# A change to a kernel

A Trainium2 kernel in Tile for eight cores. Each change is traced through the code before it is run; then its result is given, and at the end why.

## The inputs

From the reference program:

~~~python
D_MODEL = 1024
BATCH = 1
SEQ = 1024
DEPTH = 1
HEAD_DIM = 64
SB_HEADS = 8
DIFF_HEADS = 4
SB_WIDTH = SB_HEADS * HEAD_DIM
DIFF_QK_WIDTH = DIFF_HEADS * 2 * HEAD_DIM
DIFF_V_WIDTH = DIFF_HEADS * 2 * HEAD_DIM
N_BRANCHES = 2
IN_WIDTH = 3 * SB_WIDTH + 2 * DIFF_QK_WIDTH + DIFF_V_WIDTH + N_BRANCHES * D_MODEL
D_FF = 4 * D_MODEL
BLOCK_Q = 128
ROPE_THETA = 10000.0
LN_EPS = 1e-5
RMS_EPS = 1e-5
DEEPNORM_ALPHA = (2.0 * DEPTH) ** 0.25
DEEPNORM_BETA = (8.0 * DEPTH) ** -0.25
kernel_name = "hybrid_stickbreak_diffattn_gated_deepnorm"
_drawn_inputs = setup_float32
def setup_float32(seed: int = 0) -> dict:
    key = jax.random.key(0)
    ks = jax.random.split(key, 17)
    f32 = jnp.float32
    def dense(k, shape, fan_in, gain=1.0):
        return jax.random.normal(k, shape, f32) * (fan_in ** -0.5) * gain
    x = jax.random.normal(ks[0], (BATCH, SEQ, D_MODEL), f32)
    w_in = dense(ks[1], (DEPTH, D_MODEL, IN_WIDTH), D_MODEL)
    col_gain = np.ones((IN_WIDTH,), np.float32)
    col_gain[2 * SB_WIDTH:3 * SB_WIDTH] = DEEPNORM_BETA
    v_b_start = 3 * SB_WIDTH + 2 * DIFF_QK_WIDTH
    col_gain[v_b_start:v_b_start + DIFF_V_WIDTH] = DEEPNORM_BETA
    w_in = w_in * jnp.asarray(col_gain)
    w_branch_a = dense(ks[2], (DEPTH, SB_WIDTH, D_MODEL), SB_WIDTH, DEEPNORM_BETA)
    w_branch_b = dense(ks[3], (DEPTH, DIFF_V_WIDTH, D_MODEL), DIFF_V_WIDTH, DEEPNORM_BETA)
    w_out = dense(ks[4], (DEPTH, D_MODEL, D_MODEL), D_MODEL, DEEPNORM_BETA)
    lambda_q1 = 0.1 * jax.random.normal(ks[5], (DEPTH, HEAD_DIM), f32)
    lambda_k1 = 0.1 * jax.random.normal(ks[6], (DEPTH, HEAD_DIM), f32)
    lambda_q2 = 0.1 * jax.random.normal(ks[7], (DEPTH, HEAD_DIM), f32)
    lambda_k2 = 0.1 * jax.random.normal(ks[8], (DEPTH, HEAD_DIM), f32)
    subln_gain = 1.0 + 0.02 * jax.random.normal(ks[9], (DEPTH, 2 * HEAD_DIM), f32)
    ln1_gain = 1.0 + 0.02 * jax.random.normal(ks[10], (DEPTH, D_MODEL), f32)
    ln1_bias = 0.02 * jax.random.normal(ks[11], (DEPTH, D_MODEL), f32)
    w_ff1 = dense(ks[12], (DEPTH, D_MODEL, D_FF), D_MODEL, DEEPNORM_BETA)
    w_ff2 = dense(ks[13], (DEPTH, D_FF, D_MODEL), D_FF, DEEPNORM_BETA)
    ln2_gain = 1.0 + 0.02 * jax.random.normal(ks[14], (DEPTH, D_MODEL), f32)
    ln2_bias = 0.02 * jax.random.normal(ks[15], (DEPTH, D_MODEL), f32)
    return {"x": x, "w_in": w_in, "w_branch_a": w_branch_a, "w_branch_b": w_branch_b, "w_out": w_out,
            "lambda_q1": lambda_q1, "lambda_k1": lambda_k1, "lambda_q2": lambda_q2, "lambda_k2": lambda_k2,
            "subln_gain": subln_gain, "ln1_gain": ln1_gain, "ln1_bias": ln1_bias,
            "w_ff1": w_ff1, "w_ff2": w_ff2, "ln2_gain": ln2_gain, "ln2_bias": ln2_bias}
def setup_float32(seed=0):
    import zlib
    import numpy as np
    out = dict(_drawn_inputs(seed))
    spreads = {}
    factors = {'lambda_q1': 200.0,
     'lambda_k1': 5.066,
     'lambda_q2': 7.383,
     'lambda_k2': 8.0,
     'subln_gain': 27.045,
     'ln1_gain': 8.082,
     'ln1_bias': 7.798,
     'ln2_gain': 23.935,
     'ln2_bias': 23.699,
     'w_branch_a': 2.901}
    for name, (base, spread) in spreads.items():
        noise = np.random.default_rng([zlib.crc32(name.encode()), seed]).standard_normal(out[name].shape)
        drawn = base * np.exp(spread * noise) if base else spread * noise
        out[name] = __import__('jax').numpy.asarray(drawn.astype(out[name].dtype))
    for name, factor in factors.items():
        out[name] = (out[name] * factor).astype(out[name].dtype)
    return out
def setup_inputs():
    return {k: jnp.asarray(v).astype(jnp.bfloat16) for k, v in setup_float32(0).items()}
~~~

## The kernel

This version passes the check below. Lines that stand in the diff are not repeated here, as marked.

~~~python
import math
import numpy as np
import ml_dtypes
from concourse import bass, mybir
_ALL = ("core_a", "core_b", "hbm")
BF = mybir.dt.bfloat16
F32 = mybir.dt.float32
ACT = mybir.ActivationFunctionType
ALU = mybir.AluOpType
AX = mybir.AxisListType
ALPHA = 2.0 ** 0.25
EPS = 1e-5
LAM_INIT = 0.8 - 0.6 * math.exp(0.0)
NEG = -1.0e30
def input_shard_spec():
    return {}
def _consts():
    i = np.arange(128)
    ident = np.eye(128)
    k, q = i[:, None], i[None, :]
    m_strict = np.where(k < q, 0.0, NEG)
    m_incl = np.where(k <= q, 0.0, NEG)
    ntri = np.where(k >= q, -1.0, 0.0)
    nstr = np.where(k < q, -1.0, 0.0)
    perm = np.zeros((128, 128))
    for h in (0, 64):
        for m in range(32):
            perm[h + m + 32, h + m] = -1.0
            perm[h + m, h + m + 32] = 1.0
    mats = np.stack([ident, m_strict, m_incl, ntri, nstr, perm], axis=1)
    inv = 10000.0 ** (-np.arange(0, 64, 2, dtype=np.float32) / np.float32(64))
    ang = np.arange(1024, dtype=np.float32)[None, :] * inv.astype(np.float32)[:, None]
    cos, sin = np.cos(ang), np.sin(ang)
    cs = np.stack([np.concatenate([cos, cos, cos, cos]), np.concatenate([sin, sin, sin, sin])], axis=1)
    cs[:64] *= 0.125
    return mats.astype(ml_dtypes.bfloat16), cs.astype(ml_dtypes.bfloat16)
class Tri:
    def __init__(self, tile):
        self.tile = tile
    def __getitem__(self, key):
        _, b, q = key
        at = 1024 * b - 64 * b * (b - 1) - 128 * b
        return self.tile[:, at + q.start:at + q.stop]
def kernel(tc, ins, outs):
    nc = tc.nc
    out = outs[0]
    groups = [list(range(8))]
    mats_np, cs_np = _consts()
    mats_d = nc.inline_tensor(mats_np, name="own_mats")
    cs_d = nc.inline_tensor(cs_np, name="own_cossin")
    x_d = ins["x"][0]
# ... lines 52 to 62 stand in the diff
        xrow = pers.tile([128, 1024], BF, name="xrow")
# ... lines 64 to 279 stand in the diff
            yn = p2.tile([128, 4, 128], BF, name="yn")
            ybT = p2.tile([128, 4, 128], BF, name="ybT")
            yaT = p2.tile([128, 4, 128], BF, name="yaT")
            nc.vector.scalar_tensor_tensor(out=y[:], in0=yd_recv[:, 1:8:2, :], scalar=nlam, in1=yd_recv[:, 0:8:2, :], op0=ALU.mult, op1=ALU.add)
            nc.vector.tensor_tensor(out=ysq[:], in0=y[:], in1=y[:], op=ALU.mult)
            nc.vector.tensor_reduce(out=st[:, 0:4], in_=ysq[:], axis=AX.X, op=ALU.add)
            nc.vector.tensor_scalar(out=st[:, 4:8], in0=st[:, 0:4], scalar1=1.0 / 128, scalar2=EPS, op0=ALU.mult, op1=ALU.add)
            nc.gpsimd.tensor_tensor(out=st[:, 8:12], in0=st[:, 4:8], in1=mhalf[:], op=ALU.pow)
            for hh in range(4):
                nc.vector.tensor_scalar(out=yn[:, hh, :], in0=y[:, hh, :], scalar1=st[:, 8 + hh:9 + hh], scalar2=None, op0=ALU.mult)
            tpb = ps2.tile([128, 8, 128], BF, tag="tp", bufs=2)
            for hh in range(4):
                nc.tensor.transpose(tpb[:, hh, :], yn[:, hh, :], ident)
            nc.vector.tensor_scalar(out=ybT[:], in0=tpb[:, 0:4, :], scalar1=sublg_f[:, 0:1], scalar2=1.0 - LAM_INIT, op0=ALU.mult, op1=ALU.mult)
            tpa = ps2.tile([128, 8, 128], BF, tag="tp", bufs=2)
            yar = ya_recv[:].rearrange("p r f -> p (r f)")
# ... lines 296 to 372 stand in the diff
            o_all = share.tile([128, 8, 1024], BF, name="o_all", offset=0)
            with tc.collective(replica_groups=groups, shared_outs=[o_all[:]], sems=1) as cc:
                inc = cc.remote_dma_broadcast_einops(o_all[:], o_mine[:], remote_sem=cc.sems[0], repeat="R p f -> S p R f")
                cc.wait_inc(cc.sems[0], inc, acquire=[o_all[:]])
            nc.sync.dma_start(out=out[0].rearrange("(r p) f -> p r f", p=128), in_=o_all[:])
~~~

## The check

Each version is built for the chip and then run in the instruction-level simulator with its race detector on. The run must end, and the outputs must be finite and agree with the reference within bounds. A version can fail by a data race, a semaphore race, a deadlock, NaN or inf, wrong values, a read of memory that it has not written, or a refusal by the build. The simulator fills memory that was never written with NaN and refuses most reads of bytes that still belong to an earlier tile. Tile gives a tile its slot at its first write; tiles of one tag take their slots in the order in which the code first writes them, while other ready work may be reordered; a deadlock over slots is found when the kernel is built.

## Change 1, to the kernel above

~~~diff
--- before.py
+++ after.py
@@ -52,11 +52,19 @@
     win_d = ins["w_in"][0]
     pid_s = nc.sync.partition_id()
     pid_a = nc.scalar.partition_id()
+    sync_dep = mybir.DependencyInfo(mybir.DependencyClass.Sync, mybir.DependencyReason.DATA)
     def kp(ap):
         return ap.rearrange("(t p) c -> p t c", p=128)
+    bulk = []
+    def load(out, in_):
+        d = nc.sync.dma_start(out=out, in_=in_)
+        if len(bulk) >= 3:
+            tc.add_manual_dep(d.ins, bulk[-3].ins.name, sync_dep, reason="pace")
+        bulk.append(d)
     with (
         tc.sbuf_pool(name="pers", bufs=1) as pers,
         tc.sbuf_pool(name="share", bufs=1) as share,
+        tc.sbuf_pool(name="late", bufs=1) as late,
     ):
         mats = pers.tile([128, 6, 128], BF, name="mats")
         ident = mats[:, 0, :]
@@ -64,216 +72,254 @@
         wbra = share.tile([128, 4, 1024], BF, name="wbra", offset=0)
         wbrb = share.tile([128, 4, 1024], BF, name="wbrb", offset=8192)
         wout = share.tile([128, 8, 1024], BF, name="wout", offset=16384)
-        wff1 = pers.tile([128, 8, 3072], BF, name="wff1")
-        wff2a = pers.tile([128, 8, 1024], BF, name="wff2a")
+        wff1 = pers.tile([128, 8, 4096], BF, name="wff1")
+        wff2a = pers.tile([128, 4, 1024], BF, name="wff2a")
         lnp = pers.tile([128, 4, 1024], BF, name="lnp")
+        lncol = pers.tile([128, 2, 8], BF, name="lncol")
+        lncol_f = pers.tile([128, 2, 8], F32, name="lncol_f")
         sublg = pers.tile([128, 1], BF, name="sublg")
         sublg_f = pers.tile([128, 1], F32, name="sublg_f")
         lam4 = pers.tile([128, 4, 64], BF, name="lam4")
         lamt = pers.tile([128, 8], F32, name="lamt")
         lamp = pers.tile([128, 2, 64], F32, name="lamp")
         mhalf = pers.tile([128, 4], F32, name="mhalf")
-        nc.vector.memset(mhalf[:], -0.5)
+        nc.gpsimd.memset(mhalf[:], -0.5)
         g_send = pers.tile([128, 8, 2, 128], BF, name="g_send")
         g_recv = pers.tile([128, 8, 2, 128], BF, name="g_recv")
         ya_send = pers.tile([128, 8, 64], BF, name="ya_send")
         ya_recv = pers.tile([128, 8, 64], BF, name="ya_recv")
         yd_send = pers.tile([128, 8, 128], BF, name="yd_send")
         yd_recv = pers.tile([128, 8, 128], BF, name="yd_recv")
-        with tc.sbuf_pool(name="ph1", bufs=1) as p1:
-            xT = p1.tile([128, 8, 1024], BF, name="xT")
+        xT = late.tile([128, 8, 1024], BF, name="xT", offset=0)
+        wG = late.tile([128, 8, 256], BF, name="wG", offset=16384)
+        coll_cm = tc.collective(replica_groups=groups, shared_outs=[g_recv[:], yd_recv[:], ya_recv[:]], sems=3)
+        coll = coll_cm.__enter__()
+        def a2a(n, dst, src, pat):
+            inc = coll.remote_dma_broadcast_einops(dst[:], src[:], remote_sem=coll.sems[n], rearrange=pat)
+            coll.wait_inc(coll.sems[n], inc, acquire=[dst[:]])
+        with (
+            tc.sbuf_pool(name="ph1", bufs=1) as p1,
+            tc.psum_pool(name="ps1", bufs=1) as ps1,
+        ):
             wA = p1.tile([128, 8, 256], BF, name="wA")
             wV = p1.tile([128, 8, 192], BF, name="wV")
-            wG = p1.tile([128, 8, 256], BF, name="wG")
             cs = p1.tile([128, 2, 1024], BF, name="cs")
-            sq = p1.tile([64, 1024], BF, name="sq")
-            sk = p1.tile([64, 1024], BF, name="sk")
-            skn = p1.tile([64, 1024], BF, name="skn")
+            sq2 = p1.tile([128, 1024], BF, name="sq2")
+            skA = p1.tile([128, 1024], BF, name="skA")
             dq = p1.tile([65, 1024], BF, name="dq")
             dk = p1.tile([65, 1024], BF, name="dk")
             draw = p1.tile([128, 1024], BF, name="draw")
-            dt1 = p1.tile([128, 1024], BF, name="dt1")
-            dt2 = p1.tile([128, 1024], BF, name="dt2")
-            sv = p1.tile([128, 8, 64], BF, name="sv")
-            dv = p1.tile([128, 8, 129], BF, name="dv")
-            negm = p1.tile([128, 8], F32, name="negm")
+            dt1 = p1.tile([128, 512], BF, name="dt1")
+            dt2 = p1.tile([128, 512], BF, name="dt2")
+            vv = p1.tile([128, 8, 193], BF, name="vv")
+            m2 = p1.tile([128, 2, 8], F32, name="m2")
             negmb = p1.tile([128, 8], BF, name="negmb")
             rl = p1.tile([128, 8], F32, name="rl")
             px_cm = tc.sbuf_pool(name="px", bufs=1)
             px = px_cm.__enter__()
             x_sb = px.tile([128, 8, 1024], BF, name="x_sb")
+            def wcol(pid, base, w):
+                return kp(win_d[:, bass.ds(pid * w + base, w)])
             nc.scalar.dma_start(out=mats[:], in_=mats_d[:])
             for i in range(8):
                 nc.sync.dma_start(out=x_sb[:, i, :], in_=x_d[i * 128:(i + 1) * 128, :])
-            wcol = lambda base, w: kp(win_d[:, bass.ds(pid_a * w + base, w)])
-            nc.scalar.dma_start(out=wA[:, :, 0:64], in_=wcol(0, 64))
-            nc.scalar.dma_start(out=wA[:, :, 64:128], in_=wcol(512, 64))
-            nc.scalar.dma_start(out=wA[:, :, 128:192], in_=wcol(1536, 64))
-            nc.scalar.dma_start(out=wA[:, :, 192:256], in_=wcol(2048, 64))
-            nc.scalar.dma_start(out=cs[:], in_=cs_d[:])
-            nc.sync.dma_start(out=wV[:, :, 0:64], in_=kp(win_d[:, bass.ds(pid_s * 64 + 1024, 64)]))
+            nc.scalar.dma_start(out=wA[:, :, 0:64], in_=wcol(pid_a, 0, 64))
+            nc.scalar.dma_start(out=wA[:, :, 64:128], in_=wcol(pid_a, 512, 64))
+            nc.scalar.dma_start(out=wA[:, :, 128:192], in_=wcol(pid_a, 1536, 64))
+            nc.scalar.dma_start(out=wA[:, :, 192:256], in_=wcol(pid_a, 2048, 64))
+            nc.sync.dma_start(out=cs[:], in_=cs_d[:])
+            nc.sync.dma_start(out=wV[:, :, 0:64], in_=wcol(pid_s, 1024, 64))
             nc.sync.dma_start(out=wV[:, :, 64:192], in_=kp(win_d[:, bass.ds((pid_s // 2) * 128 + 2560, 128)]))
-            nc.sync.dma_start(out=wG[:, :, 0:128], in_=kp(win_d[:, bass.ds(pid_s * 128 + 3072, 128)]))
-            nc.sync.dma_start(out=wG[:, :, 128:256], in_=kp(win_d[:, bass.ds(pid_s * 128 + 4096, 128)]))
+            nc.sync.dma_start(out=wG[:], in_=wcol(pid_s, 3072, 256))
             for n, nm in enumerate(("lambda_q1", "lambda_k1", "lambda_q2", "lambda_k2")):
                 nc.sync.dma_start(out=lam4[:, n, :], in_=ins[nm][0:1, :].broadcast_to([128, 64]))
             nc.sync.dma_start(out=sublg[:], in_=ins["subln_gain"].rearrange("o d -> d o"))
+            nc.sync.dma_start(out=lncol[:, 0, :], in_=ins["ln1_gain"][0].rearrange("(t p) -> p t", p=128))
+            nc.sync.dma_start(out=lncol[:, 1, :], in_=ins["ln1_bias"][0].rearrange("(t p) -> p t", p=128))
             nc.sync.dma_start(out=xrow[:], in_=x_d[bass.ds(pid_s * 128, 128), :])
-            nc.sync.dma_start(out=wbrb[:], in_=kp(ins["w_branch_b"][0]))
-            nc.sync.dma_start(out=wbra[:], in_=kp(ins["w_branch_a"][0]))
-            nc.sync.dma_start(out=wout[:], in_=kp(ins["w_out"][0]))
+            load(wbrb[:], kp(ins["w_branch_b"][0]))
+            load(wbra[:], kp(ins["w_branch_a"][0]))
+            wo = kp(ins["w_out"][0])
+            for c in range(2):
+                load(wout[:, 4 * c:4 * c + 4, :], wo[:, 4 * c:4 * c + 4, :])
+            w1 = kp(ins["w_ff1"][0])
+            for c in range(8):
+                load(wff1[:, :, c * 512:(c + 1) * 512], w1[:, :, c * 512:(c + 1) * 512])
             for n, nm in enumerate(("ln1_gain", "ln1_bias", "ln2_gain", "ln2_bias")):
-                nc.sync.dma_start(out=lnp[:, n, :], in_=ins[nm][0:1, :].broadcast_to([128, 1024]))
-            w1 = kp(ins["w_ff1"][0])
-            for c in range(3):
-                nc.sync.dma_start(out=wff1[:, :, c * 1024:(c + 1) * 1024], in_=w1[:, :, c * 1024:(c + 1) * 1024])
+                load(lnp[:, n, :], ins[nm][0:1, :].broadcast_to([128, 1024]))
             w2 = kp(ins["w_ff2"][0])
-            nc.sync.dma_start(out=wff2a[:], in_=w2[:, 0:8, :])
+            load(wff2a[:], w2[:, 0:4, :])
+            nc.gpsimd.memset(dk[64:65, :], 1.0)
+            nc.gpsimd.memset(vv[:, :, 192:193], 1.0)
+            def mm():
+                return ps1.tile([128, 512], F32, name="mm", tag="mm", bufs=6)
+            def xpose(i):
+                tp = ps1.tile([128, 8, 128], BF, name="tp", tag="mm", bufs=6)
+                for t in range(8):
+                    nc.tensor.transpose(tp[:, t, :], x_sb[:, i, t * 128:(t + 1) * 128], ident)
+                if i % 2 == 0:
+                    nc.vector.tensor_copy(out=xT[:, :, i * 128:(i + 1) * 128], in_=tp[:])
+                else:
+                    nc.scalar.copy(out=xT[:, :, i * 128:(i + 1) * 128], in_=tp[:])
+            def proj_s(h):
+                hs = slice(h * 512, (h + 1) * 512)
+                pa = mm()
+                for t in range(8):
+                    nc.tensor.matmul(pa[:], wA[:, t, 0:128], xT[:, t, hs], start=t == 0, stop=t == 7)
+                nc.scalar.activation(out=sq2[0:64, hs], in_=pa[0:64, :], func=ACT.Copy, scale=0.125)
+                nc.vector.tensor_copy(out=skA[0:64, hs], in_=pa[64:128, :])
+                nc.scalar.activation(out=sq2[64:128, hs], in_=pa[0:64, :], func=ACT.Copy, scale=0.125)
+                if h == 0:
+                    nc.vector.tensor_scalar(out=skA[64:128, 0:384], in0=pa[64:128, 128:512], scalar1=-1.0, scalar2=None, op0=ALU.mult)
+                else:
+                    nc.vector.tensor_scalar(out=skA[64:128, 384:896], in0=pa[64:128, :], scalar1=-1.0, scalar2=None, op0=ALU.mult)
+            def proj_d(h):
+                hs = slice(h * 512, (h + 1) * 512)
+                pd = mm()
+                for t in range(8):
+                    nc.tensor.matmul(pd[:], wA[:, t, 128:256], xT[:, t, hs], start=t == 0, stop=t == 7)
+                nc.scalar.copy(out=draw[:, hs], in_=pd[:])
+                pr = mm()
+                nc.tensor.matmul(pr[:], mats[:, 5, :], draw[:, hs], start=True, stop=True)
+                nc.vector.tensor_tensor(out=dt1[:], in0=draw[:, hs], in1=cs[:, 0, hs], op=ALU.mult)
+                nc.vector.tensor_tensor(out=dt2[:], in0=pr[:], in1=cs[:, 1, hs], op=ALU.mult)
+                nc.vector.tensor_tensor(out=dq[0:64, hs], in0=dt1[0:64, :], in1=dt2[0:64, :], op=ALU.add)
+                nc.vector.tensor_tensor(out=dk[0:64, hs], in0=dt1[64:128, :], in1=dt2[64:128, :], op=ALU.add)
+            for i in range(4):
+                xpose(i)
+            proj_s(0)
+            for i in range(4, 8):
+                xpose(i)
+            proj_s(1)
+            proj_d(0)
+            proj_d(1)
+            px_cm.__exit__(None, None, None)
+            p1b_cm = tc.sbuf_pool(name="p1b", bufs=1, reuse_waits="tile")
+            p1b = p1b_cm.__enter__()
+            sp, aT, pT = (Tri(p1b.tile([128, 4608], BF, name=nm)) for nm in ("sp", "aT", "pT"))
+            def cols(b, h):
+                return max(128 * b, 512 * h), 512 * (h + 1)
+            def pass_a(b, h):
+                lo, hi = cols(b, h)
+                n = hi - lo
+                diag = lo == 128 * b
+                z = mm()
+                nc.tensor.matmul(z[:, 0:n], skA[0:64, 128 * b:128 * b + 128], sq2[0:64, lo:hi], start=True, stop=not diag)
+                if diag:
+                    nc.tensor.matmul(z[:, 0:128], ident, mats[:, 1, :], start=False, stop=True)
+                nc.scalar.activation(out=sp[:, b, lo:hi], in_=z[:, 0:n], func=ACT.Softplus)
+            def pass_1(i, c):
+                n = min(512, 128 * (i + 1) - 512 * c)
+                last = 512 * c + n == 128 * (i + 1)
+                zz = mm()
+                nc.tensor.matmul(zz[:, 0:n], dq[0:64, i * 128:(i + 1) * 128], dk[0:64, 512 * c:512 * c + n], start=True, stop=not last)
+                if last:
+                    nc.tensor.matmul(zz[:, n - 128:n], mats[:, 2, :], ident, start=False, stop=True)
+                nc.vector.tensor_reduce(out=m2[:, c, i:i + 1], in_=zz[:, 0:n], axis=AX.X, op=ALU.max, negate=True)
+            def rowmax(h):
+                fs = slice(4 * h, 4 * h + 4)
+                if h == 0:
+                    nc.vector.tensor_copy(out=negmb[:, fs], in_=m2[:, 0, fs])
+                else:
+                    nc.vector.tensor_tensor(out=negmb[:, fs], in0=m2[:, 0, fs], in1=m2[:, 1, fs], op=ALU.min)
+                mr = mm()
+                for i in range(4):
+                    nc.tensor.matmul(mr[64:65, i * 128:(i + 1) * 128], negmb[:, 4 * h + i:4 * h + i + 1], ident, start=True, stop=True, tile_position=(0, 64))
+                nc.vector.tensor_copy(out=dq[64:65, h * 512:(h + 1) * 512], in_=mr[64:65, :])
+            def values(i):
+                pv = mm()
+                for t in range(8):
+                    nc.tensor.matmul(pv[:, 0:192], xT[:, t, i * 128:(i + 1) * 128], wV[:, t, :], start=t == 0, stop=t == 7)
+                nc.vector.tensor_copy(out=vv[:, i, 0:192], in_=pv[:, 0:192])
+            hi_steps = [(b, 1) for b in (7, 6, 5, 4, 3, 2, 1, 0)]
+            lo_steps = [(b, 0) for b in (3, 2, 1, 0)]
+            steps = hi_steps[:4] + [s for p in zip(hi_steps[4:], lo_steps) for s in p]
+            tiles = [(i, 0) for i in range(4)] + [(i, c) for i in range(4, 8) for c in range(2)]
+            for a, p in zip(steps, tiles):
+                pass_a(*a)
+                pass_1(*p)
+            for i in range(8):
+                values(i)
+                if i == 1:
+                    rowmax(0)
+                if i == 4:
+                    rowmax(1)
             nc.vector.tensor_tensor(out=lamp[:], in0=lam4[:, 0:4:2, :], in1=lam4[:, 1:4:2, :], op=ALU.mult)
             nc.vector.tensor_reduce(out=lamt[:, 0:2], in_=lamp[:], axis=AX.X, op=ALU.add)
+            nc.vector.tensor_copy(out=sublg_f[:], in_=sublg[:])
+            nc.vector.tensor_copy(out=lncol_f[:], in_=lncol[:])
+            P = [ps1.tile([128, 512], F32, name=f"P{h}") for h in range(2)]
+            def chain(b, h):
+                lo, hi = cols(b, h)
+                base = 512 * h
+                diag = lo == 128 * b
+                first = diag and hi - lo == 128
+                if diag:
+                    nc.tensor.matmul(P[h][:, lo - base:lo - base + 128], skA[0:64, 128 * b:128 * b + 128], sq2[0:64, lo:lo + 128], start=first, stop=False, skip_group_check=True)
+                nc.tensor.matmul(P[h][:, lo - base:512], mats[:, 3, :], sp[:, b, lo:hi], start=False, stop=True, skip_group_check=True)
+                nc.scalar.activation(out=aT[:, b, lo:hi], in_=P[h][:, lo - base:512], func=ACT.Exp)
+                if diag:
+                    nc.gpsimd.affine_select(out=aT[:, b, lo:lo + 128], in_=aT[:, b, lo:lo + 128], pattern=[[1, 128]], compare_op=ALU.is_gt, fill=0.0, base=0, channel_multiplier=-1)
+                if b > 0:
+                    nc.tensor.matmul(P[h][:, lo - base:512], mats[:, 4, :], sp[:, b, lo:hi], start=False, stop=False, skip_group_check=True)
+                    nc.tensor.matmul(P[h][:, lo - base:512], skA[:, 128 * b - 128:128 * b], sq2[:, lo:hi], start=False, stop=True, skip_group_check=True)
+            def pass_2(b, h):
+                lo, hi = cols(b, h)
+                n = hi - lo
+                diag = lo == 128 * b
+                z = mm()
+                nc.tensor.matmul(z[:, 0:n], dk[:, 128 * b:128 * b + 128], dq[:, lo:hi], start=True, stop=not diag)
+                if diag:
+                    nc.tensor.matmul(z[:, 0:128], ident, mats[:, 2, :], start=False, stop=True)
+                nc.scalar.activation(out=pT[:, b, lo:hi], in_=z[:, 0:n], func=ACT.Exp)
+            def av_d(i):
+                po = mm()
+                for b in range(i + 1):
+                    nc.tensor.matmul(po[:, 0:129], pT[:, b, i * 128:(i + 1) * 128], vv[:, b, 64:193], start=b == 0, stop=b == i)
+                nc.vector.reciprocal(out=rl[:, i:i + 1], in_=po[:, 128:129])
+                nc.vector.tensor_scalar(out=yd_send[:, i, :], in0=po[:, 0:128], scalar1=rl[:, i:i + 1], scalar2=None, op0=ALU.mult)
+            def av_s(i):
+                po = mm()
+                for b in range(i + 1):
+                    nc.tensor.matmul(po[:, 0:64], aT[:, b, i * 128:(i + 1) * 128], vv[:, b, 0:64], start=b == 0, stop=b == i)
+                nc.vector.tensor_copy(out=ya_send[:, i, :], in_=po[:, 0:64])
+            fill = [(0, 0), (1, 0), (2, 0), (3, 0)] + [(b, 1) for b in range(8)]
+            for c, f in zip(steps, fill):
+                chain(*c)
+                pass_2(*f)
             nc.scalar.activation(out=lamt[:, 2:4], in_=lamt[:, 0:2], func=ACT.Exp)
             nc.vector.tensor_tensor(out=lamt[:, 4:5], in0=lamt[:, 2:3], in1=lamt[:, 3:4], op=ALU.subtract)
             nc.vector.tensor_scalar(out=lamt[:, 5:6], in0=lamt[:, 4:5], scalar1=LAM_INIT, scalar2=-1.0, op0=ALU.add, op1=ALU.mult)
             nlam = lamt[:, 5:6]
-            nc.vector.tensor_copy(out=sublg_f[:], in_=sublg[:])
-            nc.vector.memset(dk[64:65, :], 1.0)
-            nc.vector.memset(dv[:, :, 128:129], 1.0)
-            with (
-                tc.psum_pool(name="ps1", bufs=1) as ps1,
-            ):
-                for i in range(8):
-                    tp = ps1.tile([128, 8, 128], BF, tag="mm", bufs=4)
+            for i in range(8):
+                av_d(i)
+            a2a(1, yd_recv, yd_send, "R p S f -> S p R f")
+            for i in range(8):
+                av_s(i)
+            a2a(2, ya_recv, ya_send, "R p S f -> S p R f")
+            for h in range(2):
+                for g in range(2):
+                    hs = slice(h * 512, (h + 1) * 512)
+                    pg = mm()
                     for t in range(8):
-                        nc.tensor.transpose(tp[:, t, :], x_sb[:, i, t * 128:(t + 1) * 128], ident)
-                    if i % 2 == 0:
-                        nc.vector.tensor_copy(out=xT[:, :, i * 128:(i + 1) * 128], in_=tp[:])
-                    else:
-                        nc.scalar.copy(out=xT[:, :, i * 128:(i + 1) * 128], in_=tp[:])
-                px_cm.__exit__(None, None, None)
-                p1b_cm = tc.sbuf_pool(name="p1b", bufs=1, reuse_waits="tile")
-                p1b = p1b_cm.__enter__()
-                for h in range(2):
-                    hs = slice(h * 512, (h + 1) * 512)
-                    pa = ps1.tile([128, 512], F32, tag="mm", bufs=4)
-                    for t in range(8):
-                        nc.tensor.matmul(pa[:], wA[:, t, 0:128], xT[:, t, hs], start=t == 0, stop=t == 7)
-                    nc.scalar.activation(out=sq[:, hs], in_=pa[0:64, :], func=ACT.Copy, scale=0.125)
-                    nc.vector.tensor_copy(out=sk[:, hs], in_=pa[64:128, :])
-                    nc.gpsimd.tensor_scalar(out=skn[:, hs], in0=sk[:, hs], scalar1=-1.0, scalar2=None, op0=ALU.mult)
-                for h in range(2):
-                    hs = slice(h * 512, (h + 1) * 512)
-                    pd = ps1.tile([128, 512], F32, tag="mm", bufs=4)
-                    for t in range(8):
-                        nc.tensor.matmul(pd[:], wA[:, t, 128:256], xT[:, t, hs], start=t == 0, stop=t == 7)
-                    nc.scalar.copy(out=draw[:, hs], in_=pd[:])
-                    pr = ps1.tile([128, 512], F32, tag="mm", bufs=4)
-                    nc.tensor.matmul(pr[:], mats[:, 5, :], draw[:, hs], start=True, stop=True)
-                    nc.vector.tensor_tensor(out=dt1[:, hs], in0=draw[:, hs], in1=cs[:, 0, hs], op=ALU.mult)
-                    nc.vector.tensor_tensor(out=dt2[:, hs], in0=pr[:], in1=cs[:, 1, hs], op=ALU.mult)
-                    nc.vector.tensor_tensor(out=dq[0:64, hs], in0=dt1[0:64, hs], in1=dt2[0:64, hs], op=ALU.add)
-                    nc.vector.tensor_tensor(out=dk[0:64, hs], in0=dt1[64:128, hs], in1=dt2[64:128, hs], op=ALU.add)
-                sp, aT, pT = (Tri(p1b.tile([128, 4608], BF, name=nm)) for nm in ("sp", "aT", "pT"))
-                def cols(b, h):
-                    lo = max(128 * b, 512 * h)
-                    return lo, 512 * (h + 1)
-                steps = [(b, 1) for b in (7, 6, 5, 4)] + [s for b in (3, 2, 1, 0) for s in ((b, 1), (b, 0))]
-                for b, h in steps:
-                    lo, hi = cols(b, h)
-                    n = hi - lo
-                    kb = slice(128 * b, 128 * (b + 1))
-                    diag = lo == 128 * b
-                    z = ps1.tile([128, 512], F32, tag="mm", bufs=4)
-                    nc.tensor.matmul(z[:, 0:n], sk[:, kb], sq[:, lo:hi], start=True, stop=not diag)
-                    if diag:
-                        nc.tensor.matmul(z[:, 0:128], ident, mats[:, 1, :], start=False, stop=True)
-                    nc.scalar.activation(out=sp[:, b, lo:hi], in_=z[:, 0:n], func=ACT.Softplus)
-                for i in range(8):
-                    n = 128 * (i + 1)
-                    zz = ps1.tile([128, 2, 512], F32, tag="zz", bufs=1)
-                    for c in range(0, n, 512):
-                        w = min(512, n - c)
-                        last = c + w == n
-                        nc.tensor.matmul(zz[:, c // 512, 0:w], dq[0:64, i * 128:(i + 1) * 128], dk[0:64, c:c + w], start=True, stop=not last)
-                        if last:
-                            nc.tensor.matmul(zz[:, c // 512, w - 128:w], mats[:, 2, :], ident, start=False, stop=True)
-                    zf = zz[:].rearrange("p a b -> p (a b)")
-                    nc.vector.tensor_reduce(out=negm[:, i:i + 1], in_=zf[:, 0:n], axis=AX.X, op=ALU.max, negate=True)
-                nc.vector.tensor_copy(out=negmb[:], in_=negm[:])
-                for h in range(2):
-                    mr = ps1.tile([128, 512], F32, tag="mm", bufs=4)
-                    for i in range(4):
-                        nc.tensor.matmul(mr[64:65, i * 128:(i + 1) * 128], negmb[:, 4 * h + i:4 * h + i + 1], ident, start=True, stop=True, tile_position=(0, 64))
-                    nc.vector.tensor_copy(out=dq[64:65, h * 512:(h + 1) * 512], in_=mr[64:65, :])
-                for i in range(8):
-                    pv = ps1.tile([128, 512], F32, tag="mm", bufs=4)
-                    for t in range(8):
-                        nc.tensor.matmul(pv[:, 0:192], xT[:, t, i * 128:(i + 1) * 128], wV[:, t, :], start=t == 0, stop=t == 7)
-                    nc.vector.tensor_copy(out=sv[:, i, :], in_=pv[:, 0:64])
-                    nc.vector.tensor_copy(out=dv[:, i, 0:128], in_=pv[:, 64:192])
-                for g in range(2):
-                    for h in range(2):
-                        hs = slice(h * 512, (h + 1) * 512)
-                        pg = ps1.tile([128, 512], F32, tag="mm", bufs=4)
-                        for t in range(8):
-                            nc.tensor.matmul(pg[:], wG[:, t, g * 128:(g + 1) * 128], xT[:, t, hs], start=t == 0, stop=t == 7)
-                        gt = p1.tile([128, 512], F32, tag="gt", bufs=2)
-                        nc.scalar.activation(out=gt[:], in_=pg[:], func=ACT.Tanh, scale=0.5)
-                        nc.vector.tensor_scalar(out=g_send[:, 4 * h:4 * h + 4, g, :], in0=gt[:].rearrange("p (s f) -> p s f", s=4), scalar1=0.5, scalar2=0.5, op0=ALU.mult, op1=ALU.add)
-                P = [ps1.tile([128, 512], F32, name=f"P{h}") for h in range(2)]
-                seen = [False, False]
-                for b, h in steps:
-                    lo, hi = cols(b, h)
-                    n = hi - lo
-                    kb = slice(128 * b, 128 * (b + 1))
-                    diag = lo == 128 * b
-                    pc = P[h][:, lo - 512 * h:hi - 512 * h]
-                    nc.tensor.matmul(pc, sk[:, kb], sq[:, lo:hi], start=not seen[h], stop=False, skip_group_check=True)
-                    nc.tensor.matmul(pc, mats[:, 3, :], sp[:, b, lo:hi], start=False, stop=True, skip_group_check=True)
-                    seen[h] = True
-                    nc.scalar.activation(out=aT[:, b, lo:hi], in_=pc, func=ACT.Exp)
-                    if diag:
-                        nc.gpsimd.affine_select(out=aT[:, b, lo:lo + 128], in_=aT[:, b, lo:lo + 128], pattern=[[1, 128]], compare_op=ALU.is_gt, fill=0.0, base=0, channel_multiplier=-1)
-                    if b > 0:
-                        nc.tensor.matmul(pc, mats[:, 4, :], sp[:, b, lo:hi], start=False, stop=False, skip_group_check=True)
-                        nc.tensor.matmul(pc, skn[:, kb], sq[:, lo:hi], start=False, stop=True, skip_group_check=True)
-                for b, h in steps[::-1]:
-                    lo, hi = cols(b, h)
-                    n = hi - lo
-                    kb = slice(128 * b, 128 * (b + 1))
-                    diag = lo == 128 * b
-                    z = ps1.tile([128, 512], F32, tag="mm", bufs=4)
-                    nc.tensor.matmul(z[:, 0:n], dk[:, kb], dq[:, lo:hi], start=True, stop=not diag)
-                    if diag:
-                        nc.tensor.matmul(z[:, 0:128], ident, mats[:, 2, :], start=False, stop=True)
-                    nc.scalar.activation(out=pT[:, b, lo:hi], in_=z[:, 0:n], func=ACT.Exp)
-                for i in range(8):
-                    po = ps1.tile([128, 512], F32, tag="mm", bufs=4)
-                    for b in range(i + 1):
-                        nc.tensor.matmul(po[:, 0:129], pT[:, b, i * 128:(i + 1) * 128], dv[:, b, :], start=b == 0, stop=b == i)
-                    nc.vector.reciprocal(out=rl[:, i:i + 1], in_=po[:, 128:129])
-                    nc.vector.tensor_scalar(out=yd_send[:, i, :], in0=po[:, 0:128], scalar1=rl[:, i:i + 1], scalar2=None, op0=ALU.mult)
-                for i in range(8):
-                    po = ps1.tile([128, 512], F32, tag="mm", bufs=4)
-                    for b in range(i + 1):
-                        nc.tensor.matmul(po[:, 0:64], aT[:, b, i * 128:(i + 1) * 128], sv[:, b, :], start=b == 0, stop=b == i)
-                    nc.vector.tensor_copy(out=ya_send[:, i, :], in_=po[:, 0:64])
+                        nc.tensor.matmul(pg[:], wG[:, t, g * 128:(g + 1) * 128], xT[:, t, hs], start=t == 0, stop=t == 7)
+                    gt = p1.tile([128, 512], F32, tag="gt", bufs=1)
+                    nc.scalar.activation(out=gt[:], in_=pg[:], func=ACT.Tanh, scale=0.5)
+                    nc.vector.tensor_scalar(out=g_send[:, 4 * h:4 * h + 4, g, :], in0=gt[:].rearrange("p (s f) -> p s f", s=4), scalar1=0.5, scalar2=0.5, op0=ALU.mult, op1=ALU.add)
+            a2a(0, g_recv, g_send, "R p S g f -> S p R g f")
             p1b_cm.__exit__(None, None, None)
-        def a2a(dst, src, nm, pat):
-            with tc.collective(replica_groups=groups, shared_outs=[dst[:]], sems=1, stream=nm) as cc:
-                inc = cc.remote_dma_broadcast_einops(dst[:], src[:], remote_sem=cc.sems[0], rearrange=pat)
-                cc.wait_inc(cc.sems[0], inc, acquire=[dst[:]])
-        a2a(g_recv, g_send, None, "R p S g f -> S p R g f")
-        a2a(yd_recv, yd_send, None, "R p S f -> S p R f")
-        a2a(ya_recv, ya_send, None, "R p S f -> S p R f")
+        coll_cm.__exit__(None, None, None)
         with (
-            tc.sbuf_pool(name="ph2", bufs=1) as p2,
-            tc.psum_pool(name="ps2", bufs=1) as ps2,
+            tc.sbuf_pool(name="ph2", bufs=1, reuse_waits="tile") as p2,
+            tc.psum_pool(name="ps2", bufs=1, reuse_waits="tile") as ps2,
         ):
-            wff1b = p2.tile([128, 8, 1024], BF, name="wff1b")
-            nc.sync.dma_start(out=wff1b[:], in_=w1[:, :, 3072:4096])
-            wff2b = p2.tile([128, 16, 1024], BF, name="wff2b")
-            for c in range(2):
-                nc.sync.dma_start(out=wff2b[:, 8 * c:8 * c + 8, :], in_=w2[:, 8 + 8 * c:16 + 8 * c, :])
+            wff2b = p2.tile([128, 20, 1024], BF, name="wff2b")
+            for c in range(5):
+                load(wff2b[:, 4 * c:4 * c + 4, :], w2[:, 4 + 4 * c:8 + 4 * c, :])
+            lna = p2.tile([128, 2, 1024], BF, name="lna")
+            nc.gpsimd.tensor_scalar(out=lna[:], in0=lnp[:, 0:2, :], scalar1=ALPHA, scalar2=None, op0=ALU.mult)
+            xa = p2.tile([128, 1024], BF, name="xa", tag="xa")
+            nc.gpsimd.tensor_scalar(out=xa[:], in0=xrow[:], scalar1=ALPHA, scalar2=None, op0=ALU.mult)
             y = p2.tile([128, 4, 128], F32, name="y")
             ysq = p2.tile([128, 4, 128], F32, name="ysq")
             st = p2.tile([128, 16], F32, name="st")
@@ -296,77 +342,84 @@
             for hh in range(4):
                 nc.tensor.transpose(tpa[:, hh, :], yar[:, hh * 128:(hh + 1) * 128], ident)
             nc.vector.tensor_copy(out=yaT[:], in_=tpa[:, 0:4, :])
-            mT = p2.tile([128, 8, 128], BF, name="mT")
+            mT = late.tile([128, 8, 128], BF, name="mT", offset=16384)
+            pAB = {}
             for dd in range(2):
-                pA = ps2.tile([128, 4, 128], F32, tag="A", bufs=1)
-                pB = ps2.tile([128, 4, 128], F32, tag="B", bufs=1)
-                for j in range(4):
-                    dcol = slice((4 * dd + j) * 128, (4 * dd + j + 1) * 128)
-                    for e in range(4):
-                        nc.tensor.matmul(pB[:, j, :], wbrb[:, e, dcol], ybT[:, e, :], start=e == 0, stop=e == 3)
-                    for e in range(4):
-                        nc.tensor.matmul(pA[:, j, :], wbra[:, e, dcol], yaT[:, e, :], start=e == 0, stop=e == 3)
-                gs = slice(4 * dd, 4 * dd + 4)
-                tB = p2.tile([128, 4, 128], F32, tag="tB", bufs=1)
-                tA = p2.tile([128, 4, 128], F32, tag="tA", bufs=1)
-                nc.vector.tensor_tensor(out=tB[:], in0=pB[:], in1=g_recv[:, gs, 1, :], op=ALU.mult)
-                nc.vector.tensor_tensor(out=tA[:], in0=pA[:], in1=g_recv[:, gs, 0, :], op=ALU.mult)
-                nc.vector.tensor_tensor(out=mT[:, gs, :], in0=tA[:], in1=tB[:], op=ALU.add)
-            def layer_norm(ps, xhat):
-                bs = p2.tile([128, 2, 6], F32, tag="bs", bufs=2)
-                mv = p2.tile([128, 4], F32, tag="mv", bufs=2)
-                for n in range(2):
-                    nc.vector.bn_stats(out=bs[:, n, :], in_=ps[n][:])
+                for nm, w, yT in (("B", wbrb, ybT), ("A", wbra, yaT)):
+                    ps = ps2.tile([128, 4, 128], F32, name=f"p{nm}{dd}", tag=nm, bufs=2 if nm == "A" else 2)
+                    pAB[nm, dd] = ps
+                    for j in range(4):
+                        dcol = slice((4 * dd + j) * 128, (4 * dd + j + 1) * 128)
+                        for e in range(4):
+                            nc.tensor.matmul(ps[:, j, :], w[:, e, dcol], yT[:, e, :], start=e == 0, stop=e == 3)
+            for dd in range(2):
+                tB = late.tile([128, 4, 128], BF, name="tB", offset=12288 + 2048 * dd)
+                tA = late.tile([128, 4, 128], BF, name="tA", offset=13312 + 2048 * dd)
+                ga = g_recv[:, 2 * dd:2 * dd + 2, :, :].rearrange("p r g f -> p (r g) f")
+                gb = g_recv[:, 4 + 2 * dd:6 + 2 * dd, :, :].rearrange("p r g f -> p (r g) f")
+                nc.vector.tensor_tensor(out=tB[:], in0=pAB["B", dd][:], in1=gb, op=ALU.mult)
+                nc.vector.tensor_tensor(out=tA[:], in0=pAB["A", dd][:], in1=ga, op=ALU.mult)
+                nc.vector.tensor_tensor(out=mT[:, 4 * dd:4 * dd + 4, :], in0=tA[:], in1=tB[:], op=ALU.add)
+            def norm_stats(bs):
+                mv = p2.tile([128, 4], F32, name="mv", tag="mv", bufs=2)
                 nc.vector.bn_aggr(out=mv[:, 0:2], in_=bs[:].rearrange("p a b -> p (a b)"))
                 nc.vector.tensor_scalar(out=mv[:, 3:4], in0=mv[:, 1:2], scalar1=EPS, scalar2=None, op0=ALU.add)
                 nc.gpsimd.tensor_tensor(out=mv[:, 2:3], in0=mv[:, 3:4], in1=mhalf[:, 0:1], op=ALU.pow)
                 nc.vector.scalar_tensor_tensor(out=mv[:, 3:4], in0=mv[:, 0:1], scalar=-1.0, in1=mv[:, 2:3], op0=ALU.mult, op1=ALU.mult)
+                return mv
+            def normed(ps, xhat, mv):
                 nc.vector.tensor_scalar(out=xhat[:, 0:512], in0=ps[0][:], scalar1=mv[:, 0:1], scalar2=mv[:, 2:3], op0=ALU.subtract, op1=ALU.mult)
                 nc.scalar.activation(out=xhat[:, 512:1024], in_=ps[1][:], func=ACT.Identity, bias=mv[:, 3:4], scale=mv[:, 2:3])
-            xa = p2.tile([128, 1024], BF, name="xa", tag="xa")
-            nc.gpsimd.tensor_scalar(out=xa[:], in0=xrow[:], scalar1=ALPHA, scalar2=None, op0=ALU.mult)
-            ph = "m"
-            pm = [ps2.tile([128, 512], F32, name=f"acc{n}_{ph}", tag=f"acc{n}", bufs=1) for n in range(2)]
+            bs1 = p2.tile([128, 2, 6], F32, name="bs1")
+            pm = []
             for n in range(2):
                 ns = slice(n * 512, (n + 1) * 512)
+                pm.append(ps2.tile([128, 512], F32, name=f"pm{n}", tag=f"acc{n}", bufs=1))
                 nc.tensor.matmul(pm[n][:], ident, xa[:, ns], start=True, stop=False)
                 for t in range(8):
                     nc.tensor.matmul(pm[n][:], mT[:, t, :], wout[:, t, ns], start=False, stop=t == 7)
-            xhat = p2.tile([128, 1024], BF, name="xhat", tag="xhat")
-            layer_norm(pm, xhat)
-            x1 = p2.tile([128, 1024], BF, name="x1")
-            nc.vector.tensor_tensor(out=x1[:], in0=xhat[:], in1=lnp[:, 0, :], op=ALU.mult)
-            nc.vector.tensor_tensor(out=x1[:], in0=x1[:], in1=lnp[:, 1, :], op=ALU.add)
-            xa2 = p2.tile([128, 1024], BF, name="xa2")
-            nc.gpsimd.tensor_scalar(out=xa2[:], in0=x1[:], scalar1=ALPHA, scalar2=None, op0=ALU.mult)
-            x1T = p2.tile([128, 8, 128], BF, name="x1T")
+                nc.vector.bn_stats(out=bs1[:, n, :], in_=pm[n][:])
+            mv1 = norm_stats(bs1)
+            xhat = late.tile([128, 1024], BF, name="xhat", offset=18432)
+            normed(pm, xhat, mv1)
+            x1T = late.tile([128, 8, 128], BF, name="x1T", offset=8192)
             tpx = ps2.tile([128, 8, 128], BF, tag="tp", bufs=2)
             for t in range(8):
-                nc.tensor.transpose(tpx[:, t, :], x1[:, t * 128:(t + 1) * 128], ident)
-            nc.vector.tensor_copy(out=x1T[:], in_=tpx[:])
+                nc.tensor.transpose(tpx[:, t, :], xhat[:, t * 128:(t + 1) * 128], ident)
+                if t % 3 < 2:
+                    nc.vector.tensor_scalar(out=x1T[:, t, :], in0=tpx[:, t, :], scalar1=lncol_f[:, 0, t:t + 1], scalar2=lncol_f[:, 1, t:t + 1], op0=ALU.mult, op1=ALU.add)
+                else:
+                    nc.scalar.activation(out=x1T[:, t, :], in_=tpx[:, t, :], func=ACT.Identity, scale=lncol_f[:, 0, t:t + 1], bias=lncol_f[:, 1, t:t + 1])
+            xa2 = late.tile([128, 1024], BF, name="xa2", offset=10240)
+            nc.gpsimd.tensor_tensor(out=xa2[:], in0=xhat[:], in1=lna[:, 0, :], op=ALU.mult)
+            nc.gpsimd.tensor_tensor(out=xa2[:], in0=xa2[:], in1=lna[:, 1, :], op=ALU.add)
             wff2c = share.tile([128, 8, 1024], BF, name="wff2c", offset=16384)
-            nc.sync.dma_start(out=wff2c[:], in_=w2[:, 24:32, :])
-            hT = p2.tile([128, 32, 128], BF, name="hT")
+            for c in range(2):
+                load(wff2c[:, 4 * c:4 * c + 4, :], w2[:, 24 + 4 * c:28 + 4 * c, :])
+            hT = late.tile([128, 32, 128], BF, name="hT", offset=0)
             for c in range(8):
-                ph = ps2.tile([128, 4, 128], F32, tag="h", bufs=2)
+                ph = ps2.tile([128, 4, 128], F32, tag="AB"[c % 2], bufs=2)
                 for j in range(4):
                     f = 4 * c + j
                     for t in range(8):
-                        w = wff1[:, t, f * 128:(f + 1) * 128] if f < 24 else wff1b[:, t, (f - 24) * 128:(f - 23) * 128]
-                        nc.tensor.matmul(ph[:, j, :], w, x1T[:, t, :], start=t == 0, stop=t == 7)
+                        nc.tensor.matmul(ph[:, j, :], wff1[:, t, f * 128:(f + 1) * 128], x1T[:, t, :], start=t == 0, stop=t == 7)
                 hr = p2.tile([128, 4, 128], BF, tag="hr", bufs=2)
                 nc.scalar.activation(out=hr[:], in_=ph[:], func=ACT.Relu)
                 nc.vector.tensor_tensor(out=hT[:, 4 * c:4 * c + 4, :], in0=hr[:], in1=ph[:], op=ALU.mult)
-            ph = "f"
-            pf = [ps2.tile([128, 512], F32, name=f"acc{n}_{ph}", tag=f"acc{n}", bufs=1) for n in range(2)]
+            bs2 = p2.tile([128, 2, 6], F32, name="bs2")
+            pf = []
             for n in range(2):
                 ns = slice(n * 512, (n + 1) * 512)
-                nc.tensor.matmul(pf[n][:], ident, xa2[:, ns], start=True, stop=False)
+                pf.append(ps2.tile([128, 512], F32, name=f"pf{n}", tag=f"acc{n}", bufs=1))
                 for f in range(32):
-                    w = wff2a[:, f, ns] if f < 8 else wff2b[:, f - 8, ns] if f < 24 else wff2c[:, f - 24, ns]
-                    nc.tensor.matmul(pf[n][:], hT[:, f, :], w, start=False, stop=f == 31)
+                    w = wff2a[:, f, ns] if f < 4 else wff2b[:, f - 4, ns] if f < 24 else wff2c[:, f - 24, ns]
+                    nc.tensor.matmul(pf[n][:], hT[:, f, :], w, start=f == 0, stop=f == 31)
+                    if f == 16:
+                        nc.tensor.matmul(pf[n][:], ident, xa2[:, ns], start=False, stop=False)
+                nc.vector.bn_stats(out=bs2[:, n, :], in_=pf[n][:])
+            mv2 = norm_stats(bs2)
             xh2 = p2.tile([128, 1024], BF, name="xh2", tag="xhat")
-            layer_norm(pf, xh2)
+            normed(pf, xh2, mv2)
             o_mine = p2.tile([128, 1024], BF, name="o_mine", tag="xa")
             nc.vector.tensor_tensor(out=o_mine[:], in0=xh2[:], in1=lnp[:, 2, :], op=ALU.mult)
             nc.vector.tensor_tensor(out=o_mine[:], in0=o_mine[:], in1=lnp[:, 3, :], op=ALU.add)
~~~

### Trace

1. Diff in order.
- Hunk 1: a paced `load()` with a manual edge to `bulk[-3]`; a new pool `late`.
- Hunk 2, storage: `wff1` grows to 4096 columns and `wff2a` shrinks to 4 blocks. `lncol` and `lncol_f` are new. `xT` and `wG` move to `late`. `sq2`, `skA`, `vv` and `m2` replace `sq/sk/skn`, `sv/dv` and `negm`.
- Hunk 2, work: one collective with three semaphores stays open over phase 1. Gate columns are 256 per core. PSUM tag `mm` has six buffers, plus P0 and P1. The stick-breaking chain is fused.
- Hunk 2, phase 2 start: `reuse_waits="tile"`, a 20-block `wff2b`, `lna`, `xa`.
- Hunk 3: `mT`, `tA/tB`, `xhat`, `x1T`, `xa2` and `hT` go to `late` at fixed offsets. FFN PSUM uses tags A and B. Norm 1's gain and bias are applied after the transpose. The residual is added at f == 16.

2. SBUF, phase 1, in bytes per partition padded to 32. `pers`: 1536 + 2048 + 65536 + 8192 + 8192 + 32 + 64 + 32 + 32 + 512 + 32 + 512 + 32 + 8192 (g) + 2048 (ya) + 4096 (yd) = 101088. `share` 32768, `late` 20480: running 154336. `p1`: 4096 + 3072 + 4096 + five of 2048 + 2048 (dt1, dt2) + 3104 + 64 + 32 + 32 + 2048 (gt) = 28832, giving 183168. `p1b` adds 3 × 9216 = 27648: 210816. The Trainium skill puts the usable size at about 208 KiB, 212992. It fits by 2176.

3. SBUF, phase 2. `p2`: 40960 + 4096 (lna) + 2048 (xa) + 4096 (y, ysq) + 64 (st) + 3072 (yn, ybT, yaT) + 64 (mv, two) + 128 (bs1, bs2) + 2048 (hr, two) + 2048 (xh2) = 58624. 154336 + 58624 = 212960, 32 bytes under 212992. It fits on this count; any reserve the builder takes beyond the scratch is not visible.

4. PSUM. ps1: `mm` 6 + P0 + P1 = 8 banks; the bf16 `tp` of 8 × 128 is exactly 2 KiB. ps2: tp 2, A 2, B 2, acc0, acc1 = 8. The order B0, A0, B1, A1 fills A and B. `ph` at c = 0 takes A after the `tA` product has read A0. Each tile is drained by work that needs no later tile of its tag, so no slot cycle forms.

5. Are the gate columns still right? Core r holds 3072 + 256r to 3072 + 256r + 255; r = 7 ends at 5120 = IN_WIDTH. Branch A gates come from ranks 0-3, B from 4-7. For dd = 1, `ga` reads ranks 2 and 3, whose (r g) blocks are features 512..1023, matching `4 * dd + j`. `gb` reads ranks 6 and 7. Closed.

6. `skA` upper half: h = 0 puts -k of keys 128..511 at columns 0..383; h = 1 puts keys 512..1023 at 384..895. `skA[:, 128*b-128:128*b]` therefore gives k of block b-1 below and -k of block b above. For b = 7 the columns are 768..895. Columns 896..1023 of the upper half are never written, but only `skA[0:64, ...]` reads that far. `sq2` holds q in both halves.

7. Chain, h = 1. b = 7: lo 896, `first` true, start on P1[384:512], which clears the bank's bits. `mats[:, 3]` adds, Exp reads, `mats[:, 4]` adds, and the fused matmul adds k6·q - k7·q. b = 6: the diagonal matmul writes 256:384 with clear bits, so it overwrites; 384:512 already holds k6·q. b = 3: lo 512, not diagonal; k3·q came from b = 4's fused matmul. b = 0 skips the update. For h = 0, b = 3 starts P0 with `hi - lo == 128`. The telescoping equals the former add and subtract. No other group shares P0 or P1.

8. Row maxima. `tiles` has 12 entries, as `steps` does. For i = 4: c = 0 gives n = 512 unmasked, c = 1 gives n = 128 masked. The values are negated, so `min` gives minus the overall maximum; `rowmax(0)` reads only column 0 for i < 4, which is written. Row 64 of `dq` gets both halves before `pass_2`, and row 64 of `dk` is the gpsimd memset. `vv[:, b, 64:193]` includes the ones at 192. `fill` covers all 12 regions of `pT`.

9. Engine rules. ScalarE writes `sq2[64:128]` from `pa[0:64]`: starts 64 and 0, a quadrant shift; the Trainium skill states no bar to it. The `dk` add reads two SBUF inputs both starting at partition 64. New gpsimd work (`lna`, `xa2`, memsets) touches only SBUF. ACT and DVE both read `pa` and `tpx`; Tile serializes same-bank accesses of two engines within a tensor.

10. `late` overlays. `hT` 0-8192, `x1T` 8192-10240, `xa2` 10240-12288, `tB/tA` 12288-16384, `mT` 16384-18432, `xhat` 18432-20480: disjoint among themselves. All lie over `xT` or `wG`, whose last readers are the gate matmuls, and Tile's release of each old tile covers all its accessors. `wff2c` over `wout` follows the same route. Does `reuse_waits="tile"` lose an order for ph2? Each tile still waits for the old tiles beneath it, as p1b over px does.

11. Pacing and the collective. Each load's edge names an earlier load, and `wff2c` waits for `wout`, whose readers need only earlier loads. If the manual edge ran the other way it would cycle; the instruction-then-name form reads as the first waiting on the named one. The three exchanges have distinct semaphores, receive buffers and waits, and each send precedes its own wait on every core. How the builder treats other work inside an open collective is not shown.

12. Phase 2 values. `lncol[p, t]` is gain[128t + p], matching feature rows of `x1T[:, t, :]`. Its DMA is strided, one descriptor per element, 1024 in all: slow, not illegal. `xa2 = xhat·(αg) + αb`, and `lna` is written from `lnp` first. FFN weights: f < 4 `wff2a`, 4..23 `wff2b[f-4]`, 24..31 `wff2c`; five loads fill 20 blocks. The pf group starts at f = 0, stops at 31, with the identity add between. `tA/tB` in bf16 round once more before a bf16 `mT`, a small loss.

13. Forecast: no fault followed to a failure. The riskiest points are phase 2's 32-byte margin and the overlays of `xT` by `late` tiles, closed by the sum in step 3 and by per-tile releases. The fused `skA[:, 128 * b - 128:128 * b]` read is closed by the two writes that fill 0..895. The version is expected to pass.

Verdict before the run: it passes the check (chance of passing: 77 in 100).

### Result

The version was refused by the build.

~~~text
ValueError: Not enough space for pool "ph2" with 57.25 kb per partition, max_allocated=0 in MemoryType.SB. There was 57.125 kb per partition left
Pool allocated at kernel.py:366
~~~

## Trying a fix

The message asks 57.25 kb for `ph2`, which is 58624 bytes: exactly step 3's sum. It leaves 57.125 kb, 58496 bytes. Pools `pers`, `share` and `late` hold 101088 + 32768 + 20480 = 154336, so the limit the builder works to is 212832, 160 below step 3's 212992. `ph2` is therefore 128 bytes too large. The change's new p2 tiles, the 40960-byte `wff2b` and the 4096-byte `lna`, with the larger `wff1` in `pers`, used up the room. Phase 1's 210816 stays under 212832. A repair can take at least 128 bytes from p2 without enlarging another pool. `xh2` is 2048 bytes and is first written after the FFN, when `xhat`, of equal size at offset 18432 of `late`, has had its last reader, so it can lie there.

~~~diff
--- before.py
+++ after.py
@@ -419,5 +419,5 @@
                 nc.vector.bn_stats(out=bs2[:, n, :], in_=pf[n][:])
             mv2 = norm_stats(bs2)
-            xh2 = p2.tile([128, 1024], BF, name="xh2", tag="xhat")
+            xh2 = late.tile([128, 1024], BF, name="xh2", offset=18432)
             normed(pf, xh2, mv2)
             o_mine = p2.tile([128, 1024], BF, name="o_mine", tag="xa")
~~~

`ph2` falls to 56576 bytes, 1920 under the 58496 left, and `late` still ends at 20480. The first write of `xh2` waits for the transposes and the `xa2` product that read `xhat`; both precede the FFN in its data flow, so no cycle forms. The remaining risk is a fault the refusal hid, in the open collective, the paced loads or the other overlays. Chance of passing: 80 in 100.

The patched version passed the check.

The build, the race detector and the value check accept the patched version, which was not run on a chip. The patch cures the fault and gives up no part of the change; `xh2` comes after `xhat`'s readers by data anyway. Two points need correcting. "new p2 tiles": `wff2b` grew from 32768 bytes, while `wff1b`, 16384, left. "both precede the FFN": the `xa2` product need only precede the identity matmul at `f == 16`.

## Why change 1 failed

The refusal itself shows the deciding rule: a pool must fit into what the open pools leave. Where no tile is placed by offset, its size is the sum of its slots, and tiles that share a tag share slots sized to the largest. The Trainium skill gives 208 KiB only as approximately usable. No printed line accounts for the 160 bytes that the builder lacks.

Before the change `pers` and `share` held 125568 and the phase 2 pool 83200, or 208768 in all, 4064 under the builder's limit. The change holds more open across both phases: `pers` grows by 8288 and `late` adds 20480, while the phase 2 pool shrinks by only 24576. The total rises by 4192, which is 128 more than that spare.

Of tiles placed by offset that overlap, the later one waits for the last use of the earlier ones on its bytes, so placing `xh2` over `xhat` needs no further order.

The build refuses the failing version, so no program exists and nothing reaches a chip.

The trace in hindsight. Step 3 went wrong in its conclusion, "It fits on this count". Its sums for `ph2` and for the open pools were right. The limit was the unchecked part: 212992 comes from an approximate figure, and 32 bytes of margin were taken as enough.

The step itself noted that "any reserve the builder takes beyond the scratch is not visible", yet step 13 called the point "closed by the sum in step 3". A margin of 32 bytes, the size of one padded small tile, against an approximate limit closes nothing. The printed `tag="xhat"` on `xh2`, with no other tile left under that tag since `xhat` moved to `late`, showed 2048 bytes spent on a slot nothing shared.

Step 2's spare of 2176 is 2016 by the same 160. Step 11's order of send before wait is true of the code, but by default `wait_inc` executes nothing and makes this core's later uses of the acquired buffers wait. Step 12's "1024 in all" is the count for one of the two `lncol` loads; together they move 2048 elements. None of these points changes the result. The patched version passes with the overlays of step 10 and the paced loads of step 11 in place.

To carry over. When the byte sum of all pools open at once lands only a few hundred bytes or less under the approximate 208 KiB, the sum does not settle that the version fits, because the builder's real limit can lie a little lower (160 bytes here).
